# Mixer phase: fourth differential-attention head moved to the seven-product scheme, a right-side SBUF pool for attention operands, earlier operand loads and new interleaving paces

A Trainium2 kernel in Tile, reviewed for correctness before it was run.

## The reference

~~~python
import math
import jax, jax.numpy as jnp
from jax import lax
import numpy as np
D_MODEL = 2048
BATCH = 1
SEQ = 512
DEPTH = 1
GLA_HEADS = 4
GLA_DK = 128
GLA_DV = 256
GLA_RANK = 16
GLA_TAU = 16.0
GLA_CHUNK = 64
DIFF_HEADS = 4
DIFF_DQK = 128
DIFF_DV = 2 * DIFF_DQK
Q_BLOCK = 128
D_FF = 5632
CONV_W = 3
EPS = 1e-6
GLA_QK = GLA_HEADS * GLA_DK
GLA_V = GLA_HEADS * GLA_DV
DIFF_QK = DIFF_HEADS * 2 * DIFF_DQK
DIFF_V = DIFF_HEADS * DIFF_DV
MIX_WIDTH = GLA_V + DIFF_V
IN_SPLITS = (GLA_QK, GLA_QK, GLA_V, GLA_V, GLA_RANK, DIFF_QK, DIFF_QK, DIFF_V)
IN_COLS = sum(IN_SPLITS)
kernel_name = 'hybrid_gla_diffattn_convffn'
def rmsnorm(x, g):
    xf = x.astype(jnp.float32)
    y = xf * lax.rsqrt(jnp.mean(xf * xf, axis=-1, keepdims=True) + EPS)
    return (y * g.astype(jnp.float32)).astype(x.dtype)
def gla_chunked(q, k, v, log_a):
    B, S = q.shape[0], q.shape[1]
    n = S // GLA_CHUNK
    def to_chunks(t):
        t = t.astype(jnp.float32).reshape(B, n, GLA_CHUNK, GLA_HEADS, t.shape[-1])
        return jnp.transpose(t, (1, 0, 3, 2, 4))
    qc = to_chunks(q * (GLA_DK ** -0.5))
    kc, vc, ac = to_chunks(k), to_chunks(v), to_chunks(log_a)
    causal = jnp.tril(jnp.ones((GLA_CHUNK, GLA_CHUNK), dtype=bool))
    def step(state, inp):
        qi, ki, vi, ai = inp
        b = jnp.cumsum(ai, axis=2)
        o_inter = jnp.einsum('bhcd,bhde->bhce', qi * jnp.exp(b), state)
        diff = b[:, :, :, None, :] - b[:, :, None, :, :]
        decay = jnp.exp(jnp.where(causal[:, :, None], diff, -jnp.inf))
        scores = jnp.einsum('bhid,bhjd,bhijd->bhij', qi, ki, decay)
        o_intra = jnp.einsum('bhij,bhje->bhie', scores, vi)
        b_last = b[:, :, -1:, :]
        state = (jnp.exp(b_last[:, :, 0, :])[..., None] * state
                 + jnp.einsum('bhcd,bhce->bhde', ki * jnp.exp(b_last - b), vi))
        return state, o_inter + o_intra
    s0 = jnp.zeros((B, GLA_HEADS, GLA_DK, GLA_DV), jnp.float32)
    _, o = lax.scan(step, s0, (qc, kc, vc, ac))
    return jnp.transpose(o, (1, 0, 3, 2, 4)).reshape(B, S, GLA_HEADS, GLA_DV)
def diff_attention(q, k, v, lam):
    B, S = q.shape[0], q.shape[1]
    nb = S // Q_BLOCK
    slopes = jnp.asarray(2.0 ** (-8.0 * np.arange(1, DIFF_HEADS + 1) / DIFF_HEADS), jnp.float32)
    qb = jnp.transpose(q.reshape(B, nb, Q_BLOCK, DIFF_HEADS, 2, DIFF_DQK), (1, 0, 2, 3, 4, 5))
    k_pos = jnp.arange(S, dtype=jnp.int32)
    scale = DIFF_DQK ** -0.5
    def block(args):
        qi, bi = args
        q_pos = bi * Q_BLOCK + jnp.arange(Q_BLOCK, dtype=jnp.int32)
        dist = q_pos[:, None] - k_pos[None, :]
        bias = -slopes[:, None, None] * dist.astype(jnp.float32)
        s = jnp.einsum('bqhcd,bkhcd->bhcqk', qi, k,
                       preferred_element_type=jnp.float32) * scale + bias[None, :, None]
        s = jnp.where(dist >= 0, s, -jnp.inf)
        p = jax.nn.softmax(s, axis=-1)
        a = p[:, :, 0] - lam * p[:, :, 1]
        return jnp.einsum('bhqk,bkhe->bqhe', a, v.astype(jnp.float32))
    o = lax.map(block, (qb, jnp.arange(nb, dtype=jnp.int32)))
    return jnp.transpose(o, (1, 0, 2, 3, 4)).reshape(B, S, DIFF_HEADS, DIFF_DV)
def token_mixer(h, w_in, w_alpha_up, b_alpha, gla_norm, lambda_q1, lambda_k1,
                lambda_q2, lambda_k2, diff_norm, w_o, lambda_init):
    B, S, _ = h.shape
    proj = h @ w_in
    offs = np.cumsum((0,) + IN_SPLITS)
    gq, gk, gv, gg, ga, dq, dk, dv = [proj[..., int(offs[i]):int(offs[i + 1])]
                                      for i in range(len(IN_SPLITS))]
    log_a = jax.nn.log_sigmoid((ga @ w_alpha_up + b_alpha).astype(jnp.float32)) / GLA_TAU
    o_a = gla_chunked(gq.reshape(B, S, GLA_HEADS, GLA_DK), gk.reshape(B, S, GLA_HEADS, GLA_DK),
                      gv.reshape(B, S, GLA_HEADS, GLA_DV), log_a.reshape(B, S, GLA_HEADS, GLA_DK))
    gate = jax.nn.silu(gg.astype(jnp.float32)).reshape(B, S, GLA_HEADS, GLA_DV)
    o_a = (rmsnorm(o_a, gla_norm) * gate).reshape(B, S, GLA_V)
    f32 = jnp.float32
    lam = (jnp.exp(jnp.sum(lambda_q1.astype(f32) * lambda_k1.astype(f32)))
           - jnp.exp(jnp.sum(lambda_q2.astype(f32) * lambda_k2.astype(f32))) + lambda_init)
    o_b = diff_attention(dq.reshape(B, S, DIFF_HEADS, 2, DIFF_DQK),
                         dk.reshape(B, S, DIFF_HEADS, 2, DIFF_DQK),
                         dv.reshape(B, S, DIFF_HEADS, DIFF_DV), lam)
    o_b = (rmsnorm(o_b, diff_norm) * (1.0 - lambda_init)).reshape(B, S, DIFF_V)
    o = jnp.concatenate([o_a, o_b], axis=-1).astype(h.dtype)
    return o @ w_o
def conv_ffn(h, w_ffn_in, conv_w, conv_b, w_ffn_out):
    S = h.shape[1]
    up = h @ w_ffn_in
    a, b = up[..., :D_FF], up[..., D_FF:]
    a_pad = jnp.pad(a, ((0, 0), (CONV_W - 1, 0), (0, 0)))
    a = (conv_w[0] * a_pad[:, 0:S] + conv_w[1] * a_pad[:, 1:S + 1]
         + conv_w[2] * a_pad[:, 2:S + 2] + conv_b)
    return (jax.nn.gelu(a, approximate=True) * b) @ w_ffn_out
def setup_inputs(seed: int = 0) -> dict:
    key = jax.random.key(seed)
    ks = jax.random.split(key, 20)
    nrm = lambda k, shape: jax.random.normal(k, shape, jnp.float32)
    gain = lambda k, n: 1.0 + 0.1 * nrm(k, (DEPTH, n))
    return {
        'x': nrm(ks[0], (BATCH, SEQ, D_MODEL)),
        'attn_pre_norm': gain(ks[1], D_MODEL),
        'w_in': nrm(ks[2], (DEPTH, D_MODEL, IN_COLS)) * D_MODEL ** -0.5,
        'w_alpha_up': nrm(ks[3], (DEPTH, GLA_RANK, GLA_QK)) * GLA_RANK ** -0.5,
        'b_alpha': 0.1 * nrm(ks[4], (DEPTH, GLA_QK)),
        'gla_norm': gain(ks[5], GLA_DV),
        'lambda_q1': 0.1 * nrm(ks[6], (DEPTH, DIFF_DQK)),
        'lambda_k1': 0.1 * nrm(ks[7], (DEPTH, DIFF_DQK)),
        'lambda_q2': 0.1 * nrm(ks[8], (DEPTH, DIFF_DQK)),
        'lambda_k2': 0.1 * nrm(ks[9], (DEPTH, DIFF_DQK)),
        'diff_norm': gain(ks[10], DIFF_DV),
        'w_o': nrm(ks[11], (DEPTH, MIX_WIDTH, D_MODEL)) * MIX_WIDTH ** -0.5,
        'attn_post_norm': gain(ks[12], D_MODEL),
        'ffn_pre_norm': gain(ks[13], D_MODEL),
        'w_ffn_in': nrm(ks[14], (DEPTH, D_MODEL, 2 * D_FF)) * D_MODEL ** -0.5,
        'conv_w': nrm(ks[15], (DEPTH, CONV_W, D_FF)) * CONV_W ** -0.5,
        'conv_b': 0.02 * nrm(ks[16], (DEPTH, D_FF)),
        'w_ffn_out': nrm(ks[17], (DEPTH, D_FF, D_MODEL)) * D_FF ** -0.5,
        'ffn_post_norm': gain(ks[18], D_MODEL),
    }
def reference(x, attn_pre_norm, w_in, w_alpha_up, b_alpha, gla_norm, lambda_q1, lambda_k1,
              lambda_q2, lambda_k2, diff_norm, w_o, attn_post_norm, ffn_pre_norm, w_ffn_in,
              conv_w, conv_b, w_ffn_out, ffn_post_norm):
    for l in range(DEPTH):
        lambda_init = 0.8 - 0.6 * math.exp(-0.3 * l)
        h = rmsnorm(x, attn_pre_norm[l])
        m = token_mixer(h, w_in[l], w_alpha_up[l], b_alpha[l], gla_norm[l], lambda_q1[l],
                        lambda_k1[l], lambda_q2[l], lambda_k2[l], diff_norm[l], w_o[l], lambda_init)
        x = x + rmsnorm(m, attn_post_norm[l])
        h = rmsnorm(x, ffn_pre_norm[l])
        f = conv_ffn(h, w_ffn_in[l], conv_w[l], conv_b[l], w_ffn_out[l])
        x = x + rmsnorm(f, ffn_post_norm[l])
    return x
_drawn_inputs = setup_inputs
def setup_inputs(seed=0):
    import zlib
    import numpy as np
    out = dict(_drawn_inputs(seed))
    spreads = {}
    factors = {'conv_b': 4.942}
    for name, (base, spread) in spreads.items():
        noise = np.random.default_rng([zlib.crc32(name.encode()), seed]).standard_normal(out[name].shape)
        drawn = base * np.exp(spread * noise) if base else spread * noise
        out[name] = __import__('jax').numpy.asarray(drawn.astype(out[name].dtype))
    for name, factor in factors.items():
        out[name] = (out[name] * factor).astype(out[name].dtype)
    return out
~~~

## The kernel before

This version passed the check below.

Parts that the change does not touch are left out, as marked.

~~~python
import math
from contextlib import ExitStack
import concourse.bass as bass
import concourse.tile as tile
from concourse import mybir
from concourse.masks import make_identity
from concourse._compat import with_exitstack
F32 = mybir.dt.float32
F32R = mybir.dt.float32r
U8 = mybir.dt.uint8
AF = mybir.ActivationFunctionType
ALU = mybir.AluOpType
AX = mybir.AxisListType
PSUM = bass.MemoryType.PSUM
P = 128
D = 2048
S = 512
NT = S // P
KT = D // P
EPS = 1e-6
GH, GDK, GDV, RANK = 4, 128, 256, 16
TAU = 16.0
DH, DQK, DDV = 4, 128, 256
DFF = 5632
NF = DFF // P
LAMBDA_INIT = 0.8 - 0.6 * math.exp(0.0)
C_GQ, C_GK, C_GV, C_GG, C_GA, C_DQ, C_DK, C_DV = 0, 512, 1024, 2048, 3072, 3088, 4112, 5136
GR = 1024
LEVELS = [64, 32, 16, 8, 4, 2, 1]
STRASSEN_HEADS = 3
GLA_PACE, DIFF_PACE = 1.45, 0.68
@with_exitstack
def hybrid_layer(ctx: ExitStack, tc: tile.TileContext, x, attn_pre_norm, w_in, w_alpha_up, b_alpha,
                 gla_norm, lambda_q1, lambda_k1, lambda_q2, lambda_k2, diff_norm, w_o,
                 attn_post_norm, ffn_pre_norm, w_ffn_in, conv_w, conv_b, w_ffn_out,
                 ffn_post_norm, out):
    nc = tc.nc
# ... lines 38 to 46 left out
    ET = mybir.EngineType
    IN_ORDER = {ET.PE, ET.Activation, ET.DVE, ET.Pool}
# ... lines 49 to 53 left out
    small = ctx.enter_context(tc.tile_pool(name="small", bufs=8))
    const = ctx.enter_context(tc.tile_pool(name="const", bufs=1))
    psm = ctx.enter_context(tc.tile_pool(name="psm", bufs=4, space=PSUM))
    psa = ctx.enter_context(tc.tile_pool(name="psa", bufs=4, space=PSUM))
    wpool = ctx.enter_context(tc.tile_pool(name="w", bufs=6))
    ident = const.tile([P, P + 72], F32, name="ident")[:, :P]
    make_identity(nc, ident)
    nhalf = const.tile([P, 4], F32, name="nhalf")
    nc.vector.memset(nhalf, -0.5)
    lam = const.tile([P, 1], F32, name="lam")
    cols = const.tile([P, 4 + 4 * NF], F32, name="cols")
    ah = const.tile([P, NT, KT, P], F32R, name="ah")
    al = const.tile([P, NT, KT, P], F32R, name="al")
    def bank(pool=None):
        return (pool or psa).tile([P, 512], F32, name="bank", tag="bank")
    SHIFT = {0: 0, 64: 16, -64: 112}
    small_pools = []
    side = [64]
    def narrow_place():
        side[0] = -side[0]
        return side[0]
    fill = []
    pace = [0.0, 0.0]
    def step(n=None):
        pace[1] += pace[0]
        while pace[1] >= 1.0:
            pace[1] -= 1.0
            while fill:
                try:
                    next(fill[0])
# ... lines 84 to 86 left out
    def drain():
        while fill:
            for _ in fill.pop(0):
                pass
    def load(src, a):
        raw = wpool.tile([P, GR], F32, name="raw", tag="raw", bufs=4)
        dma(raw.rearrange("p (a b) -> p a b", a=a), src)
        return raw
    def granule(src, a, raw=None, spare=None, place=0):
        if raw is None:
            raw = load(src, a)
        if spare in small_pools:
            hi, lo = (spare.tile([P, GR], F32R, name=v, tag="split") for v in ("whi", "wlo"))
        else:
            o = SHIFT[place]
            hi, lo = ((spare or wpool).tile([P, GR + 128], F32R, name=v, tag="split")[:, o:o + GR]
# ... lines 103 to 107 left out
    def rsqrt_mean(ss, n, width=1):
        t = small.tile([P, width], F32, name="ms", tag="ms")
        nc.gpsimd.tensor_scalar(t, ss, 1.0 / n, EPS, ALU.mult, ALU.add)
        r = small.tile([P, width], F32, name="rs", tag="rs")
        nc.gpsimd.tensor_tensor(r, t, nhalf[:, :width], ALU.pow)
        return r
    def split(hi, lo, src):
        act(hi, src, AF.Copy)
        tt(lo, src, hi.bitcast(F32), ALU.subtract)
    def transpose_into_act(src, t, slot0, n):
        for g in range(0, n, 4):
            m = min(4, n - g)
            b = bank()
            for j in range(m):
                nc.tensor.transpose(b[:, j * P:(j + 1) * P], src[:, (g + j) * P:(g + j + 1) * P], ident)
            bv = b[:, :m * P].rearrange("p (k c) -> p k c", k=m)
            split(ah[:, t, slot0 + g:slot0 + g + m, :], al[:, t, slot0 + g:slot0 + g + m, :], bv)
    def bcast_row(tile_ap, row):
        dma(tile_ap, row.partition_broadcast(P))
    def mm_t(banks, g, w, t0, t1, first=0, last=KT // 4 - 1, tick=None):
        for n in range(2):
            for k in range(4):
# ... lines 130 to 132 left out
                o = banks[n][:, t0 * P:t1 * P].rearrange("p (t c) -> p t c", c=P)
                st, sp = k == 0 and g == first, k == 3 and g == last
                mm(o, wh, ah[:, t0:t1, kk, :], start=st, stop=False)
                mm(o, wh, al[:, t0:t1, kk, :], start=False, stop=False)
                mm(o, wl, ah[:, t0:t1, kk, :], start=False, stop=sp)
                if tick and k % 2:
                    tick()
    def proj_t(w3, col, emit, order=tuple(range(KT // 4)), tick=None):
        banks = [bank(psm) for _ in range(2)]
        for g in order:
            w = granule(w3[:, 4 * g:4 * g + 4, col:col + 256], 4)
            mm_t(banks, g, w, 0, NT, order[0], order[-1], tick)
            if g == order[-1]:
                for n in range(2):
                    emit(n, banks[n])
    def mm_n(banks, t, g, w, first=None, last=None):
        for k in range(2):
            s = 2 * g + k
            st = k == 0 and (g == 0 if first is None else first)
            sp = k == 1 and (g == KT // 2 - 1 if last is None else last)
            mm(banks[t], ah[:, t, s, :], w[0][:, k, :], start=st, stop=False)
            mm(banks[t], ah[:, t, s, :], w[1][:, k, :], start=False, stop=False)
            mm(banks[t], al[:, t, s, :], w[0][:, k, :], start=False, stop=sp)
    def proj_n(w3, col, emit, order=tuple(range(KT)), first=0, banks=None, seq=tuple(range(KT // 2)), upto=KT // 2,
               after=None, tick=None):
        if banks is None:
            banks = [bank(psm) for _ in range(NT)]
        for i in range(first, upto):
            g = seq[i]
            w = granule(w3[:, order[2 * g]:order[2 * g] + 2, col:col + 512], 2)
            for t in range(NT):
                mm_n(banks, t, g, w, i == 0, i == KT // 2 - 1)
                if i == KT // 2 - 1:
                    emit(t, banks[t])
                if tick:
                    tick()
            step()
            if after:
                after(i)
# ... lines 172 to 175 left out
    def load_t(src, a):
        raw = room["rt"].tile([P, GR], F32, name="rt", tag="rt", bufs=4)
        dma(raw.rearrange("p (a b) -> p a b", a=a), src)
        return raw
    class Unit:
        def __init__(self, a, block, prods, chain, out, narrow=True):
            self.narrow = narrow
            self.a, self.block, self.prods, self.chain, self.out = a, block, prods, chain, out
            self.banks, self.b22, self.t, self.x_done = {}, None, None, False
        def run(self, seg, op, raws):
            c = seg[0]
            if seg[1] == "0":
                self.banks[c] = self.chain(c)
            for g in range(2):
                turn[0] += 1
                hl = granule(None, self.a, raws[g], spare=sp3 if sp3 and turn[0] % 4 == 0 else None,
                             place=narrow_place() if self.narrow else 0)
                self.prods(self.banks[c], op, g, hl, seg[1] == "0")
                step()
        def more(self, raws, j):
            for g in range(2):
                nc.gpsimd.dma_start(out=raws[g].rearrange("p (a b) -> p a b", a=self.a),
                                    in_=self.block(0, j, g), accum_op=ALU.add)
        def ahead(self):
            self.e = [room["rt"].tile([P, GR], F32, name="rt", tag="rt", bufs=4) for _ in range(2)]
            self.begin()
            for g in range(2):
                dma(self.e[g].rearrange("p (a b) -> p a b", a=self.a), self.block(1, 1, g))
            self.more(self.e, 1)
        def begin(self):
            self.t = [load_t(self.block(0, 0, g), self.a) for g in range(2)]
        def x0(self):
            if self.t is None:
                self.begin()
            self.run("x0", "a11", self.t)
            self.more(self.t, 1)
        def all_x(self):
            self.x0()
            self.out("x0", self.banks["x"])
            self.x1()
            self.fetch()
            self.x_done = True
        def z0(self):
            if not self.x_done:
                self.out("x0", self.banks["x"])
            self.run("z0", "s5", self.t)
            self.out("z0", self.banks["z"])
        def fetch(self):
            self.b22 = [load(self.block(1, 1, g), self.a) for g in range(2)]
        def y0(self):
            if self.b22 is None:
                self.fetch()
            for g in range(2):
                tt(self.t[g], self.t[g], self.b22[g], ALU.add)
            self.run("y0", "s2", self.t)
            self.out("y0", self.banks["y"])
        def z1(self):
            self.run("z1", "s3", self.b22)
            if not self.x_done:
                self.e = self.b22
                self.more(self.e, 1)
            self.out("z1", self.banks["z"])
        def x1(self):
            self.b21 = [load(self.block(1, 0, g), self.a) for g in range(2)]
            self.run("x1", "a12", self.b21)
            self.out("x1", self.banks["x"])
        def y1(self):
            self.run("y1", "s7", self.e)
            self.out("y1", self.banks["y"])
            for g in range(2):
                tt(self.t[g], self.t[g], self.b21[g], ALU.add)
        def y2(self):
            self.run("y2", "a22", self.t)
            self.out("y2", self.banks["y"])
    NOW = dict(skip_group_check=True)
    HK = KT // 2
# ... lines 252 to 255 left out
    def up_room(pool):
        for n in ("s5", "s2", "s3"):
            up[n] = tuple(pool.tile([P, 2, HK, P], F32R, name=f"{n}{v}", bufs=1) for v in "hl")
    def up_prods(b, op, g, w, start):
        sh, sl = up[op]
        for n in range(2):
            o = b[:, 256 * n:256 * (n + 1)].rearrange("p (t c) -> p t c", c=P)
            for k in range(4):
                wh = w[0][:, k, n * P:(n + 1) * P]
                wl = w[1][:, k, n * P:(n + 1) * P]
                kk = 4 * g + k
                mm(o, wh, sh[:, :, kk, :], start=start and kk == 0 and n == 0, stop=False, **NOW)
                mm(o, wh, sl[:, :, kk, :], start=False, stop=False, **NOW)
                mm(o, wl, sh[:, :, kk, :], start=False, stop=kk == HK - 1, **NOW)
    def token_prods(b, op, g, w, start):
        sh, sl = up[op]
        for n in range(2):
            o = b[:, 256 * n:256 * (n + 1)]
            for k in range(4):
                kk = 4 * g + k
                wh, wl = (v[:, k, :] for v in w)
                mm(o, sh[:, n, kk, :], wh, start=start and kk == 0 and n == 0, stop=False, **NOW)
                mm(o, sh[:, n, kk, :], wl, start=False, stop=False, **NOW)
                mm(o, sl[:, n, kk, :], wh, start=False, stop=kk == HK - 1, **NOW)
    def seven(ch):
        return bank(psa if ch == "y" else psm)
# ... lines 282 to 302 left out
    dram = ctx.enter_context(tc.tile_pool(name="dram", bufs=1, space=bass.MemoryType.DRAM))
    gqd, gkd, bd, dqd, dkd = ([dram.tile([P, 2, S], F32, name=f"{n}{i}") for i in range(m)]
                              for n, m in (("gqd", 2), ("gkd", 2), ("bd", 2), ("dqd", 4), ("dkd", 4)))
    gvd, dvd = ([dram.tile([P, NT, 256], F32, name=f"{n}{h}") for h in range(4)] for n in ("gvd", "dvd"))
    dod = [dram.tile([P, 2, S], F32, name=f"dod{h}") for h in range(DH)]
    god = [dram.tile([P, NT, 512], F32, name=f"god{c}") for c in range(2)]
    sgd = [dram.tile([P, NT, 512], F32, name=f"sgd{c}") for c in range(2)]
    a21d = [dram.tile([P, 2, HK, P], F32, name=f"a21{v}") for v in "hl"]
    mixer = ExitStack()
    mx1 = mixer.enter_context(tc.tile_pool(name="mx1", bufs=1))
    start = ExitStack()
    sa = start.enter_context(tc.tile_pool(name="sa", bufs=2))
    small_pools.append(sa)
    def big8(name):
        return sa.tile([P, 2048], F32, name=name, tag="big8", bufs=5)
    def first_half(c):
        gb = big8("gb")
        jb = sa.tile([P, GR], F32, name="jb", bufs=1)
# ... lines 321 to 334 left out
        def square(t):
            ss = small.tile([P, 2], F32, name="ss2", tag="ss2", bufs=4)
            for i in range(2):
                act(jb, xts[t][:, H2[i]], AF.Square, accum_out=ss[:, i:i + 1])
            sm = small.tile([P, 1], F32, name="ss", tag="ss")
# ... lines 340 to 392 left out
        prods(3, 3)
        return banks
    with tc.manual_schedule(engines=IN_ORDER):
        banks = first_half(0)
    start.close()
    sums = ExitStack()
    so = sums.enter_context(tc.tile_pool(name="so", bufs=1, reuse_waits="tile"))
    room["rt"] = rq = sums.enter_context(tc.tile_pool(name="rq", bufs=4, reuse_waits="tile"))
    mb = sums.enter_context(tc.tile_pool(name="mb", bufs=2, reuse_waits="tile"))
    up_room(so)
    def pair_tile(name="u"):
        return mb.tile([P, 2, S], F32, name=name, tag="u", bufs=4)
    dist = mx1.tile([P, S], F32, name="dist")
    nc.gpsimd.iota(dist, [[-1, S]], base=S - P, channel_multiplier=1, allow_small_or_imprecise_dtypes=True)
    nc.gpsimd.affine_select(dist, dist, [[-1, S]], ALU.is_ge, 1e34, base=S - P, channel_multiplier=1)
    masks = mx1.tile([P, 8, 4 * 64], U8, name="masks")
    sets = [pair_tile("setup").rearrange("p n t -> p (n t)") for _ in range(2)]
    for li, hs in enumerate(LEVELS):
        nb = 64 // hs
        m = sets[1][:, 64 * li:64 * (li + 1)]
# ... lines 413 to 417 left out
    keep = mb.tile([P, S], F32, name="keep", bufs=1)
    nc.vector.memset(keep, 1.0)
    nc.vector.memset(keep.rearrange("p (c x) -> p c x", c=4)[:, :, 0:1], 0.0)
    gnb = mx1.tile([P, GDV], F32, name="gnb")
    bcast_row(gnb, gla_norm[0])
    dnb = mx1.tile([P, DDV], F32, name="dnb")
    bcast_row(dnb, diff_norm[0])
    ts(dnb, dnb, 1.0 - LAMBDA_INIT, None, ALU.mult)
    lt = sets[0][:, 0:512].rearrange("p (a d) -> p a d", a=4)
    for i, v in enumerate((lambda_q1, lambda_k1, lambda_q2, lambda_k2)):
        bcast_row(lt[:, i, :], v[0])
    lp = sets[0][:, 512:768].rearrange("p (a d) -> p a d", a=2)
    ltv = lt.rearrange("p (a b) d -> p a b d", b=2)
    tt(lp, ltv[:, :, 0, :], ltv[:, :, 1, :], ALU.mult)
    ls = small.tile([P, 2], F32, name="ls", tag="ls", bufs=1)
    nc.vector.reduce_sum(ls, lp, axis=AX.X)
    le = small.tile([P, 2], F32, name="le", tag="le", bufs=1)
# ... lines 435 to 451 left out
    def gv_out(t, b):
        if not gvs:
            gvs.extend(pair_tile("gvs").rearrange("p n (t e) -> p (n t) e", e=256) for _ in range(2))
        for e in range(2):
            act(gvs[e][:, t, :], b[:, 256 * e:256 * (e + 1)], AF.Copy)
        if t == NT - 1:
            for e in range(2):
                dma(gvd[e], gvs[e])
    gate_in = []
    def forget_in():
        gar = mb.tile([P, S], F32, name="gar", tag="qs", bufs=2)[:, :256].rearrange("p (k r) -> p k r", r=RANK)
        dma(gar, w_in3[:, :, C_GA:C_GA + RANK])
        gas = mb.tile([P, GR], F32R, name="gas", tag="u", bufs=4)[:, :KT * 48].rearrange("p (k r) -> p k r", r=48)
        nc.vector.memset(gas.bitcast(F32), 0.0)
        split(gas[:, :, 0:RANK], gas[:, :, 32:32 + RANK], gar)
        wup = mb.tile([P, S], F32, name="wup", tag="qs", bufs=2)[:48, :]
# ... lines 468 to 476 left out
        gaT = mb.tile([P, S], F32, name="gaT", tag="qs", bufs=2)[:48, :]
# ... lines 478 to 535 left out
    def mix_unit(cols2, dsts, prods, store=dma):
        st = {}
        T = [slice(0, 256), slice(256, 512)]
        by_token = prods is token_prods
        def block(i, j, g):
            return w_in3[:, HK * i + 4 * g:HK * i + 4 * g + 4, cols2[j]:cols2[j] + 256]
        def tile_of(j):
# ... lines 543 to 549 left out
        def copy():
            return mb.tile([P, 2, 256], F32, name="p1", tag="p1", bufs=2)
        def done(j):
            store(dsts[j], st[j])
        return Unit(4, block, prods, seven, quarters(quad, copy, done))
    units = [mix_unit((C_GQ + 256 * h, C_GK + 256 * h), (gqd[h], gkd[h]), up_prods) for h in range(2)]
    units += [mix_unit((C_GV + 512, C_GV + 768), gvd[2:4], token_prods)]
    units += [mix_unit((C_DV + 512 * g, C_DV + 512 * g + 256), dvd[2 * g:2 * g + 2], token_prods) for g in range(2)]
    units += [mix_unit((C_DQ + 256 * h, C_DK + 256 * h), (dqd[h], dkd[h]), up_prods,
                       dma_aside if h == STRASSEN_HEADS - 1 else dma) for h in range(STRASSEN_HEADS)]
    units[0].ahead()
    fill.append(mixer_sums())
    fill.append(forget_in())
    pace[0] = 2.5
    proj_n(w_in3, C_GV, gv_out, first=4, banks=banks)
    drain()
    for v, d in zip((ah, al), a21d):
        dma(d, v[:, 2:4, :HK, :].bitcast(F32))
    fill.append(s7_sums())
    pace[0], pace[1] = 0.5, 0.0
    for i, u in enumerate(units):
        nxt = units[i + 1] if i + 1 < len(units) else None
        if i == 0:
            u.all_x()
            u.z0()
        u.y0()
        u.z1()
        if i == 0:
            drain()
            for k, r in enumerate(s7raw):
                split(up["s7"][0][:, k], up["s7"][1][:, k], r)
        if not u.x_done:
            u.x1()
        u.y1()
        if i == 1:
            fill.append(forget_gate())
            pace[0], pace[1] = 0.25, 0.0
        if nxt is not None:
            nxt.x0()
            u.y2()
            nxt.z0()
        else:
            for v, d in zip((ah, al), a21d):
                nc.gpsimd.dma_start(out=v[:, 2:4, :HK, :].bitcast(F32), in_=d)
            u.y2()
    drain()
    sums.close()
    mc = mixer.enter_context(tc.tile_pool(name="mc", bufs=2, reuse_waits="tile"))
    def tg(name):
        return mc.tile([P, S], F32, name=name, tag="tg", bufs=4)
    def td(name):
        return mc.tile([P, S], F32, name=name, tag="td", bufs=5)
    def row(tag, src):
        t = mc.tile([P, S], F32, name=tag, tag=tag, bufs={"gr": 6, "dr": 8}[tag])
        dma(t, src)
        return t
    SG = GDK ** -0.5
    tails = []
    def gla_load(h):
        return [row("gr", v[h // 2][:, h % 2, :]) for v in (gqd, gkd, bd)]
    def gla_head(h, q, k, b):
        bc = b.rearrange("p (c x) -> p c x", c=4)
        v = "p (n x) -> p n x"
        eb = mc.tile([P, S], F32, name="eb", tag="eb", bufs=2)
        sc = mc.tile([P, 4, P], F32, name="sc", tag="sc", bufs=2)
        def decay(hs):
# ... lines 616 to 618 left out
            d = tg("d")
            dv = d.rearrange(v, n=nb)
            tt(dv[:, :, :hs], ref, bv[:, :, :hs], ALU.subtract)
            tt(dv[:, :, hs:], bv[:, :, hs:], ref, ALU.subtract)
            act(d, d, AF.Exp, scale=1.0 / TAU)
            return d
        def apply(hs, d):
            nb = S // (2 * hs)
            dv = d.rearrange(v, n=nb)
            qe = mc.tile([P, 256], F32, name="qe", tag="qe", bufs=2)
            stt(qe.rearrange(v, n=nb), dv[:, :, hs:], SG, q.rearrange(v, n=nb)[:, :, hs:], ALU.mult, ALU.mult)
            tt(dv[:, :, :hs], dv[:, :, :hs], k.rearrange(v, n=nb)[:, :, :hs], ALU.mult)
            return d, qe
        def level(li, hs, d, qe):
# ... lines 633 to 645 left out
        ds = [decay(hs) for hs in LEVELS[:2]]
        nxt = apply(LEVELS[0], ds.pop(0))
        yield
        for li, hs in enumerate(LEVELS):
            cur = nxt
            if li + 2 < len(LEVELS):
                ds.append(decay(LEVELS[li + 2]))
            if li + 1 < len(LEVELS):
                nxt = apply(LEVELS[li + 1], ds.pop(0))
            if li + 2 == len(LEVELS):
                vt = mc.tile([P, NT, GDV], F32, name="gv", tag="gv", bufs=1)
                dma(vt, gvd[h])
                qb = mc.tile([P, S], F32, name="qb", tag="qb", bufs=1)
                stt(qb, q, SG, eb, ALU.mult, ALU.mult)
                kd = tg("kd")
                tt(kd.rearrange("p (c x) -> p c x", c=4), bc[:, :, P - 1:P].to_broadcast([P, 4, P]), bc, ALU.subtract)
                act(kd, kd, AF.Exp, scale=1.0 / TAU)
                tt(kd, kd, k, ALU.mult)
            level(li, hs, *cur)
            yield
        tails.append(gla_tail(h, kd, qb, eb, sc, vt))
    def gla_tail(h, kd, qb, eb, sc, vt):
        kb = bank()
        for c in range(3):
            nc.tensor.transpose(kb[:, c * P:(c + 1) * P], kd[:, c * P:(c + 1) * P], ident)
        kT = mc.tile([P, S], F32, name="kT", tag="kT", bufs=1)
        act(kT[:, :3 * P], kb[:, :3 * P], AF.Copy)
        yield
        e0 = (h % 2) * GDV
        st = None
        for c in range(4):
            vc = vt[:, c, :]
            po = bank()
            if c:
                mm(po[:, :GDV], qb[:, c * P:(c + 1) * P], st, start=True, stop=False)
            mm(po[:, :GDV], sc[:, c, :], vc, start=c == 0, stop=True)
            ss = small.tile([P, 1], F32, name="ss", tag="ss")
            act(po[:, GDV:], po[:, :GDV], AF.Square, accum_out=ss)
            r = rsqrt_mean(ss, GDV)
            go = mc.tile([P, GDV], F32, name="go", tag="go", bufs=2)
            stt(go, po[:, :GDV], r, gnb, ALU.mult, ALU.mult)
            dma_aside(god[h // 2][:, c, e0:e0 + GDV], go)
            if c < 3:
                pk = bank()
                mm(pk[:, :GDV], kT[:, c * P:(c + 1) * P], vc, start=True, stop=True)
                ns = mc.tile([P, GDV], F32, name="st", tag="st", bufs=2)
                if c == 0:
                    nc.vector.tensor_copy(ns, pk[:, :GDV])
                else:
                    stt(ns, st, eb[:, c * P + P - 1:c * P + P], pk[:, :GDV], ALU.mult, ALU.add)
                st = ns
            yield
        heads_done[0] = h + 1
    SC = DQK ** -0.5
    qk, vs = {}, {}
    def diff_load(h):
        qk[h] = [[row("dr", d[h][:, n, :]) for n in range(2)] for d in (dqd, dkd)]
        vs[h] = mc.tile([P, NT, DDV], F32, name="dv", tag="dv", bufs=2)
        dma(vs[h], dvd[h])
    def probs(h, qb):
        slope = 2.0 ** (-8.0 * (h + 1) / DH)
        q, k = qk[h]
        nk = (qb + 1) * P
        ps, ls = [], []
        for c in range(2):
            sb = bank()
            mm(sb[:, :nk], q[c][:, qb * P:(qb + 1) * P], k[c][:, :nk], start=True, stop=True)
            s = td("s")
            stt(s[:, :nk], dist[:, S - nk:], -slope / SC, sb[:, :nk], ALU.mult, ALU.add)
            mxv = small.tile([P, 1], F32, name="mxv", tag="mxv")
            nc.vector.reduce_max(mxv, s[:, :nk], axis=AX.X)
            nm = small.tile([P, 1], F32, name="nm", tag="nm")
            ts(nm, mxv, -SC, None, ALU.mult)
            l = small.tile([P, 1], F32, name="l", tag="l")
            act(s[:, :nk], s[:, :nk], AF.Exp, bias=nm, scale=SC, accum_out=l)
            r = small.tile([P, 1], F32, name="rl", tag="rl")
# ... lines 722 to 724 left out
        r2 = small.tile([P, 1], F32, name="r2", tag="r2")
# ... lines 726 to 728 left out
        return ps[0]
    def turned(h, qb, p):
        nk = (qb + 1) * P
        tb = bank()
        for j in range(qb + 1):
            nc.tensor.transpose(tb[:, j * P:(j + 1) * P], p[:, j * P:(j + 1) * P], ident)
        aT = td("aT")
        act(aT[:, :nk], tb[:, :nk], AF.Copy)
        return aT
    def values(h, qb, aT):
        po = bank()
        for j in range(qb + 1):
            mm(po[:, :DDV], aT[:, j * P:(j + 1) * P], vs[h][:, j, :], start=j == 0, stop=j == qb)
        ss = small.tile([P, 1], F32, name="ss", tag="ss")
        act(po[:, DDV:], po[:, :DDV], AF.Square, accum_out=ss)
        r = rsqrt_mean(ss, DDV)
        on = mc.tile([P, DDV], F32, name="on", tag="on", bufs=2)
        stt(on, po[:, :DDV], r, dnb, ALU.mult, ALU.mult)
        return on
    def store(h, qb, on):
# ... lines 749 to 751 left out
        o = mc.tile([P, 2, P], F32, name="do", tag="do", bufs=2)
        act(o, ob[:, :2 * P].rearrange("p (j c) -> p j c", j=2), AF.Copy)
        dma(dod[h][:, :, qb * P:(qb + 1) * P], o)
        if qb == NT - 1:
            heads_done[2] = h + 1
    heads_done = [0, STRASSEN_HEADS, 0]
    gla_in = {0: gla_load(0)}
    diff_load(0)
    def gla_chain():
        for h in range(GH):
            if h + 1 < GH:
                gla_in[h + 1] = gla_load(h + 1)
            old = list(tails)
            tails.clear()
            for _ in gla_head(h, *gla_in[h]):
                for g in old:
                    next(g, None)
                yield
            for g in old:
                for _ in g:
                    yield
        yield from tails[0]
    def diff_chain():
        todo = [(h, qb) for h in range(DH) for qb in range(NT)]
        held = [None] * 3
        while todo or any(held):
            for j, f in enumerate((store, values, turned)):
                if held[j]:
                    at, r = held[j]
                    r = f(*at, r)
                    held[j] = None
                    if j:
                        held[j - 1] = at, r
                if j == 1:
                    yield
            if todo and todo[0][0] < heads_done[1]:
                h, qb = todo.pop(0)
                if h not in qk:
                    diff_load(h)
                held[2] = (h, qb), probs(h, qb)
                if qb == NT - 2 and h + 1 < heads_done[1]:
                    diff_load(h + 1)
            yield
    chains = {"gla": [gla_chain(), GLA_PACE / 4, 0.0], "diff": [diff_chain(), DIFF_PACE / 2, -0.5]}
    def advance(n):
        if n in chains and next(chains[n][0], 0) == 0:
            del chains[n]
    def tick():
        for n, c in list(chains.items()):
            c[2] += c[1]
            if c[2] >= 1.0:
                c[2] -= 1.0
                advance(n)
        if turns:
            turns.pop(0)()
    turns = []
    def stage_qk(dsts, col, h, order=tuple(range(4))):
        def emit(n, b):
            t = mc.tile([P, S], F32, name="qs", tag="sg", bufs=3)
            act(t, b, AF.Copy)
            dma(dsts[h][:, n, :], t)
        proj_t(w_in3, col + 256 * h, emit, order, tick)
    def gate(c):
        def emit(t, b):
            sg = mc.tile([P, S], F32, name="sg", tag="sg", bufs=3)
            act(sg, b, AF.Sigmoid)
            tt(sg, sg, b, ALU.mult)
            dma(sgd[c][:, t, :], sg)
        return emit
    def gla_rows(c):
        while heads_done[0] < 2 * c + 2:
            advance("gla")
        at = []
        def fetch(t):
            sg = mc.tile([P, S], F32, name="sg", tag="sg", bufs=3)
            dma(sg, sgd[c][:, t, :])
            o = mc.tile([P, S], F32, name="ro", tag="ro", bufs=2)
            dma(o, god[c][:, t, :])
            tt(o, o, sg, ALU.mult)
            at.append(o)
        def run(t):
            if t > 1:
                transpose_into_act(at[t - 2], t - 2, 8 + 4 * c, 4)
            if t < NT:
                fetch(t)
        turns.extend(lambda t=t: run(t) for t in range(NT + 2))
    def reload(h):
        while heads_done[2] <= h:
            advance("diff")
        for n in range(2):
            src = row("dr", dod[h][:, n, :])
            split(ah[:, :, 2 * h + n, :], al[:, :, 2 * h + n, :], src.rearrange("p (t c) -> p t c", c=P))
    def after_gate(i):
        if i in (5, 6):
            reload(i - 5)
        if i == 7:
            gla_rows(0)
    def after_out(i):
        if i == 1:
            reload(2)
        if i == 2:
            gla_rows(1)
    LATE = (4, 5, 6, 7, 0, 1, 2, 3)
    FIRST = (0, 1, 4, 5, 2, 6, 7, 3)
    order = [(s + 8) % 16 for s in range(KT)]
    with tc.manual_schedule(engines={ET.PE}):
        for h in range(STRASSEN_HEADS, DH):
            late = (2, 3, 0, 1) if h == STRASSEN_HEADS else (0, 1, 2, 3)
            stage_qk(dqd, C_DQ, h, late)
            stage_qk(dkd, C_DK, h)
            heads_done[1] = h + 1
        proj_n(w_in3, C_GG, gate(0), seq=LATE, tick=tick)
        proj_n(w_in3, C_GG + 512, gate(1), after=after_gate, tick=tick)
        banks = proj_n(w_o3, 0, None, order, seq=FIRST, upto=7, after=after_out, tick=tick)
        while chains:
            tick()
    reload(DH - 1)
    mixer.close()
    x1d = [dram.tile([P, D], F32, name=f"x1d{t}") for t in range(NT)]
    wo = ExitStack()
    sp2 = wo.enter_context(tc.tile_pool(name="sp2", bufs=8, reuse_waits="tile"))
    small_pools.append(sp2)
    wp = wo.enter_context(tc.tile_pool(name="wo", bufs=1, reuse_waits="tile"))
    g1 = wp.tile([P, D], F32, name="g1")
    m = [wp.tile([P, D], F32, name=f"m{t}") for t in range(NT)]
    g2 = wp.tile([P, D], F32, name="g2")
    bcast_row(g1, attn_post_norm[0])
    ssm = [wp.tile([P, 4], F32, name=f"ssm{t}") for t in range(NT)]
# ... lines 880 to 883 left out
    for c in range(3):
        here = dict(first=7, banks=banks, seq=FIRST) if c == 0 else {}
        proj_n(w_o3, 512 * c, lambda t, b, c=c: evac_m(c, t, b), order, **here)
        if c == 0:
            bcast_row(g2, ffn_pre_norm[0])
    def to_ffn():
        banks = [bank(psm) for _ in range(NT)]
        w, wa, wb, xr, rs = {}, {}, {}, {}, {}
        def weights(g):
# ... lines 893 to 896 left out
        def evac(t):
            xr[t] = wp.tile([P, D], F32, name="xr", tag="xr", bufs=2)
            dma(xr[t], x2[t * P:(t + 1) * P, :])
            evac_m(3, t, banks[t])
            ss = small.tile([P, 1], F32, name="ss", tag="ss")
# ... lines 902 to 906 left out
        def square(t):
            ss = small.tile([P, 1], F32, name="ss", tag="ss")
# ... lines 909 to 919 left out
        for g in range(KT // 2):
            weights(g)
        for t in range(NT):
            prods(t, 0)
        prods(0, 1, 2, 3, 4, 5, 6, 7)
# ... lines 925 to 976 left out
    NG = NF // 4
    rp = ctx.enter_context(tc.tile_pool(name="rp", bufs=4, reuse_waits="tile"))
    fp = ctx.enter_context(tc.tile_pool(name="fa", bufs=2, reuse_waits="tile"))
    sums = ExitStack()
    so = sums.enter_context(tc.tile_pool(name="so", bufs=1, reuse_waits="tile"))
    ud0 = dram.tile([P, 4, S], F32, name="ud0")
    SN = ("a11", "a12", "a22", "s5", "s2", "s7", "s3")
    sd = [{n: dram.tile([P, 2, S], F32, name=f"sd{c}{n}") for n in SN} for c in range(NG // 2)]
    def pair_tile():
        return fp.tile([P, 2, S], F32, name="u", tag="u", bufs=6)
# ... lines 987 to 1049 left out
    def up_unit(gi, br):
        col0 = DFF * br + 512 * gi
        T = [slice(0, 256), slice(256, 512)]
        st = {}
        def block(i, j, g):
            return w_f3[:, HK * i + 4 * g:HK * i + 4 * g + 4, col0 + 256 * j:col0 + 256 * (j + 1)]
        def quad(half, j):
# ... lines 1057 to 1059 left out
        def copy():
            return fp.tile([P, 2, 256], F32, name="p1", tag="p1", bufs=2)
# ... lines 1062 to 1076 left out
    def token_sums(gi, u0, u1):
        c, i = (gi - 1) // 2, (gi - 1) % 2
        T = [slice(0, 256), slice(256, 512)]
        a11, a21, a12, a22 = u0[:, :, T[0]], u0[:, :, T[1]], u1[:, :, T[0]], u1[:, :, T[1]]
        def put(n, src):
            dma(sd[c][n][:, i, :].rearrange("p (n t) -> p n t", n=2), src)
        def add(n, x, y, op):
            t = fp.tile([P, 2, 256], F32, name=n, tag="p1" if gi == NG - 1 and n in ("s7", "s3") else "sum", bufs=2)
# ... lines 1085 to 1098 left out
    def stage(c, n):
        raw = staged[c, n] = ff.tile([P, GR], F32, name="st", tag="st", bufs=4)
# ... lines 1101 to 1119 left out
    def down_unit(c, cb):
        def block(i, j, g):
            gi = 2 * c + 1 + g
            col = 1024 * cb + 512 * j
# ... lines 1124 to 1136 left out
    for i, u in enumerate(ups):
# ... lines 1138 to 1143 left out
        if nxt is None:
            sums.close()
            ff = ctx.enter_context(tc.tile_pool(name="ff", bufs=2, reuse_waits="tile"))
# ... lines 1147 to 1171 left out
    accp = [ff.tile([P, D // 2], F32, name=f"accp{j}", bufs=1) for j in range(2)]
    acc = [None, None] + [[ff.tile([P, D // 2], F32, name=f"acc{t}", tag=f"acc{t}{b}", bufs=1) for b in range(2)]
# ... lines 1174 to 1177 left out
    ssf = [small.tile([P, 4], F32, name=f"ssf{t}", tag=f"ssf{t}", bufs=1) for t in range(NT)]
# ... lines 1179 to 1214 left out
    def ffn_out_weights(gi, c):
        return [granule(w_y3[:, 4 * gi + 2 * q:4 * gi + 2 * q + 2, 512 * c:512 * (c + 1)], 2,
                        spare=sp3 if (c, q) == (3, 1) else None) for q in range(2)]
    def ffn_out_part(us, gr, t, c):
        b = bank()
        for k in range(4):
# ... lines 1221 to 1228 left out
    def gain(t, c, eng):
        a = quarter(acc[t], c)
        jk = fp.tile([P, S], F32, name="jk6", tag="p1", bufs=2)
        act(jk, a, AF.Square, accum_out=ssf[t][:, c:c + 1])
        eng.tensor_tensor(a, a, quarter(g3, c), ALU.mult)
    def last_group(gi, us):
# ... lines 1235 to 1259 left out
        with tc.manual_schedule(engines=IN_ORDER):
            gr = [ffn_out_weights(gi, c) for c in (2, 3)]
            for t in range(NT):
# ... lines 1263 to 1270 left out
                ss = small.tile([P, 1], F32, name="ss", tag="ss")
# ... lines 1272 to 1275 left out
    for q, at in enumerate(((3, 1), (0, 0))):
        raw = ff.tile([P, GR], F32, name="st", tag="st", bufs=4)
# ... lines 1278 to 1283 left out
_INS = ['x', 'attn_pre_norm', 'w_in', 'w_alpha_up', 'b_alpha', 'gla_norm', 'lambda_q1', 'lambda_k1',
        'lambda_q2', 'lambda_k2', 'diff_norm', 'w_o', 'attn_post_norm', 'ffn_pre_norm', 'w_ffn_in',
        'conv_w', 'conv_b', 'w_ffn_out', 'ffn_post_norm']
_OUTS = [((1, 512, 2048), 'float32')]
def kernel(**inputs):
# ... lines 1289 to 1295 left out
    for name in _INS:
        a = _np.ascontiguousarray(inputs[name])
        arrays[f"in_{name}_dram"] = a
        args.append(nc.dram_tensor(f"in_{name}_dram", a.shape, _mybir.dt.from_np(a.dtype), kind="ExternalInput").ap())
    for i, (shape, dtype) in enumerate(_OUTS):
        dt = _mybir.dt.from_np(_np.dtype(dtype))
        args.append(nc.dram_tensor(f"out_{i}_dram", shape, dt, kind="ExternalOutput").ap())
# ... lines 1303 to 1308 left out
~~~

## The change

All four differential heads now get their q and k from the seven-product units, so the plain projection of the last head goes away. The sums `s5`, `s2` and `s3` sit in a pool on the right side of SBUF that closes once the last unit has used them. A new pool `ga` takes that space, so the first GLA and differential operands load while the last three products still run. With fewer ticks left, the two chains run at higher paces, and the row reloads before the output projection start earlier.

~~~diff
--- before.py
+++ after.py
@@ -26,10 +26,10 @@
 LAMBDA_INIT = 0.8 - 0.6 * math.exp(0.0)
 C_GQ, C_GK, C_GV, C_GG, C_GA, C_DQ, C_DK, C_DV = 0, 512, 1024, 2048, 3072, 3088, 4112, 5136
 GR = 1024
 LEVELS = [64, 32, 16, 8, 4, 2, 1]
-STRASSEN_HEADS = 3
-GLA_PACE, DIFF_PACE = 1.45, 0.68
+STRASSEN_HEADS = 4
+GLA_PACE, DIFF_PACE = 2.15, 0.95
 @with_exitstack
 def hybrid_layer(ctx: ExitStack, tc: tile.TileContext, x, attn_pre_norm, w_in, w_alpha_up, b_alpha,
                  gla_norm, lambda_q1, lambda_k1, lambda_q2, lambda_k2, diff_norm, w_o,
                  attn_post_norm, ffn_pre_norm, w_ffn_in, conv_w, conv_b, w_ffn_out,
@@ -144,8 +144,10 @@
             mm_t(banks, g, w, 0, NT, order[0], order[-1], tick)
             if g == order[-1]:
                 for n in range(2):
                     emit(n, banks[n])
+            if tick is None:
+                step()
     def mm_n(banks, t, g, w, first=None, last=None):
         for k in range(2):
             s = 2 * g + k
             st = k == 0 and (g == 0 if first is None else first)
@@ -180,9 +182,9 @@
     class Unit:
         def __init__(self, a, block, prods, chain, out, narrow=True):
             self.narrow = narrow
             self.a, self.block, self.prods, self.chain, self.out = a, block, prods, chain, out
-            self.banks, self.b22, self.t, self.x_done = {}, None, None, False
+            self.banks, self.b22, self.b21, self.t, self.x_done = {}, None, None, None, False
         def run(self, seg, op, raws):
             c = seg[0]
             if seg[1] == "0":
                 self.banks[c] = self.chain(c)
@@ -234,10 +236,13 @@
             if not self.x_done:
                 self.e = self.b22
                 self.more(self.e, 1)
             self.out("z1", self.banks["z"])
+        def fetch21(self):
+            self.b21 = [load(self.block(1, 0, g), self.a) for g in range(2)]
         def x1(self):
-            self.b21 = [load(self.block(1, 0, g), self.a) for g in range(2)]
+            if self.b21 is None:
+                self.fetch21()
             self.run("x1", "a12", self.b21)
             self.out("x1", self.banks["x"])
         def y1(self):
             self.run("y1", "s7", self.e)
@@ -395,12 +400,14 @@
     with tc.manual_schedule(engines=IN_ORDER):
         banks = first_half(0)
     start.close()
     sums = ExitStack()
-    so = sums.enter_context(tc.tile_pool(name="so", bufs=1, reuse_waits="tile"))
+    early = ExitStack()
+    so = early.enter_context(tc.tile_pool(name="so", bufs=1, side="right", reuse_waits="tile"))
     room["rt"] = rq = sums.enter_context(tc.tile_pool(name="rq", bufs=4, reuse_waits="tile"))
     mb = sums.enter_context(tc.tile_pool(name="mb", bufs=2, reuse_waits="tile"))
     up_room(so)
+    so.tile([P, 120], F32, name="pad", bufs=1)
     def pair_tile(name="u"):
         return mb.tile([P, 2, S], F32, name=name, tag="u", bufs=4)
     dist = mx1.tile([P, S], F32, name="dist")
     nc.gpsimd.iota(dist, [[-1, S]], base=S - P, channel_multiplier=1, allow_small_or_imprecise_dtypes=True)
@@ -566,21 +573,39 @@
     for v, d in zip((ah, al), a21d):
         dma(d, v[:, 2:4, :HK, :].bitcast(F32))
     fill.append(s7_sums())
     pace[0], pace[1] = 0.5, 0.0
+    qk, vs, gla_in = {}, {}, {}
+    def row(tag, src):
+        t = ga.tile([P, S], F32, name=tag, tag=tag, bufs={"gr": 6, "dr": 8}[tag])
+        dma(t, src)
+        return t
+    def gla_load(h):
+        return [row("gr", v[h // 2][:, h % 2, :]) for v in (gqd, gkd, bd)]
+    def diff_load(h):
+        qk[h] = [[row("dr", d[h][:, n, :]) for n in range(2)] for d in (dqd, dkd)]
+        vs[h] = ga.tile([P, NT, DDV], F32, name="dv", tag="dv", bufs=2)
+        dma(vs[h], dvd[h])
     for i, u in enumerate(units):
         nxt = units[i + 1] if i + 1 < len(units) else None
         if i == 0:
             u.all_x()
             u.z0()
         u.y0()
         u.z1()
+        if nxt is None:
+            early.close()
+            ga = mixer.enter_context(tc.tile_pool(name="ga", bufs=2, side="right", reuse_waits="tile"))
+            u.fetch21()
+            gla_in[0] = gla_load(0)
         if i == 0:
             drain()
             for k, r in enumerate(s7raw):
                 split(up["s7"][0][:, k], up["s7"][1][:, k], r)
         if not u.x_done:
             u.x1()
+        if nxt is None:
+            diff_load(0)
         u.y1()
         if i == 1:
             fill.append(forget_gate())
             pace[0], pace[1] = 0.25, 0.0
@@ -598,16 +623,10 @@
     def tg(name):
         return mc.tile([P, S], F32, name=name, tag="tg", bufs=4)
     def td(name):
         return mc.tile([P, S], F32, name=name, tag="td", bufs=5)
-    def row(tag, src):
-        t = mc.tile([P, S], F32, name=tag, tag=tag, bufs={"gr": 6, "dr": 8}[tag])
-        dma(t, src)
-        return t
     SG = GDK ** -0.5
     tails = []
-    def gla_load(h):
-        return [row("gr", v[h // 2][:, h % 2, :]) for v in (gqd, gkd, bd)]
     def gla_head(h, q, k, b):
         bc = b.rearrange("p (c x) -> p c x", c=4)
         v = "p (n x) -> p n x"
         eb = mc.tile([P, S], F32, name="eb", tag="eb", bufs=2)
@@ -652,11 +671,11 @@
                 ds.append(decay(LEVELS[li + 2]))
             if li + 1 < len(LEVELS):
                 nxt = apply(LEVELS[li + 1], ds.pop(0))
             if li + 2 == len(LEVELS):
-                vt = mc.tile([P, NT, GDV], F32, name="gv", tag="gv", bufs=1)
+                vt = ga.tile([P, NT, GDV], F32, name="gv", tag="gv", bufs=1)
                 dma(vt, gvd[h])
-                qb = mc.tile([P, S], F32, name="qb", tag="qb", bufs=1)
+                qb = ga.tile([P, S], F32, name="qb", tag="qb", bufs=1)
                 stt(qb, q, SG, eb, ALU.mult, ALU.mult)
                 kd = tg("kd")
                 tt(kd.rearrange("p (c x) -> p c x", c=4), bc[:, :, P - 1:P].to_broadcast([P, 4, P]), bc, ALU.subtract)
                 act(kd, kd, AF.Exp, scale=1.0 / TAU)
@@ -696,13 +715,8 @@
                 st = ns
             yield
         heads_done[0] = h + 1
     SC = DQK ** -0.5
-    qk, vs = {}, {}
-    def diff_load(h):
-        qk[h] = [[row("dr", d[h][:, n, :]) for n in range(2)] for d in (dqd, dkd)]
-        vs[h] = mc.tile([P, NT, DDV], F32, name="dv", tag="dv", bufs=2)
-        dma(vs[h], dvd[h])
     def probs(h, qb):
         slope = 2.0 ** (-8.0 * (h + 1) / DH)
         q, k = qk[h]
         nk = (qb + 1) * P
@@ -754,17 +768,15 @@
         dma(dod[h][:, :, qb * P:(qb + 1) * P], o)
         if qb == NT - 1:
             heads_done[2] = h + 1
     heads_done = [0, STRASSEN_HEADS, 0]
-    gla_in = {0: gla_load(0)}
-    diff_load(0)
     def gla_chain():
         for h in range(GH):
-            if h + 1 < GH:
-                gla_in[h + 1] = gla_load(h + 1)
             old = list(tails)
             tails.clear()
-            for _ in gla_head(h, *gla_in[h]):
+            for n, _ in enumerate(gla_head(h, *gla_in[h])):
+                if n == 2 and h + 1 < GH:
+                    gla_in[h + 1] = gla_load(h + 1)
                 for g in old:
                     next(g, None)
                 yield
             for g in old:
@@ -806,15 +818,15 @@
             turns.pop(0)()
     turns = []
     def stage_qk(dsts, col, h, order=tuple(range(4))):
         def emit(n, b):
-            t = mc.tile([P, S], F32, name="qs", tag="sg", bufs=3)
+            t = ga.tile([P, S], F32, name="qs", tag="sg", bufs=3)
             act(t, b, AF.Copy)
             dma(dsts[h][:, n, :], t)
         proj_t(w_in3, col + 256 * h, emit, order, tick)
     def gate(c):
         def emit(t, b):
-            sg = mc.tile([P, S], F32, name="sg", tag="sg", bufs=3)
+            sg = ga.tile([P, S], F32, name="sg", tag="sg", bufs=3)
             act(sg, b, AF.Sigmoid)
             tt(sg, sg, b, ALU.mult)
             dma(sgd[c][:, t, :], sg)
         return emit
@@ -822,20 +834,22 @@
         while heads_done[0] < 2 * c + 2:
             advance("gla")
         at = []
         def fetch(t):
-            sg = mc.tile([P, S], F32, name="sg", tag="sg", bufs=3)
+            sg = ga.tile([P, S], F32, name="sg", tag="sg", bufs=3)
             dma(sg, sgd[c][:, t, :])
             o = mc.tile([P, S], F32, name="ro", tag="ro", bufs=2)
             dma(o, god[c][:, t, :])
             tt(o, o, sg, ALU.mult)
             at.append(o)
-        def run(t):
-            if t > 1:
-                transpose_into_act(at[t - 2], t - 2, 8 + 4 * c, 4)
-            if t < NT:
-                fetch(t)
-        turns.extend(lambda t=t: run(t) for t in range(NT + 2))
+        def run(i):
+            if i % 2 == 0:
+                t = i // 2
+                if t > 1:
+                    transpose_into_act(at[t - 2], t - 2, 8 + 4 * c, 4)
+                if t < NT:
+                    fetch(t)
+        turns.extend(lambda i=i: run(i) for i in range(2 * NT + 3))
     def reload(h):
         while heads_done[2] <= h:
             advance("diff")
         for n in range(2):
@@ -843,15 +857,14 @@
             split(ah[:, :, 2 * h + n, :], al[:, :, 2 * h + n, :], src.rearrange("p (t c) -> p t c", c=P))
     def after_gate(i):
         if i in (5, 6):
             reload(i - 5)
-        if i == 7:
+        if i == 6:
             gla_rows(0)
     def after_out(i):
         if i == 1:
+            gla_rows(1)
             reload(2)
-        if i == 2:
-            gla_rows(1)
     LATE = (4, 5, 6, 7, 0, 1, 2, 3)
     FIRST = (0, 1, 4, 5, 2, 6, 7, 3)
     order = [(s + 8) % 16 for s in range(KT)]
     with tc.manual_schedule(engines={ET.PE}):
@@ -862,9 +875,9 @@
             heads_done[1] = h + 1
         proj_n(w_in3, C_GG, gate(0), seq=LATE, tick=tick)
         proj_n(w_in3, C_GG + 512, gate(1), after=after_gate, tick=tick)
         banks = proj_n(w_o3, 0, None, order, seq=FIRST, upto=7, after=after_out, tick=tick)
-        while chains:
+        while chains or turns:
             tick()
     reload(DH - 1)
     mixer.close()
     x1d = [dram.tile([P, D], F32, name=f"x1d{t}") for t in range(NT)]
~~~

## The check

The check is the build for the chip, then a run in the instruction-level simulator with its race detector on. The run must end, and the outputs must be finite and agree with the reference within bounds. The ways it can end:

A. it passes
B. a data race: two accesses to the same memory (SBUF, PSUM or DRAM) that nothing orders, a PSUM bank conflict among them
C. a semaphore race: a wait that different increments can meet, or an increment or clear that is not ordered with a wait and can change what the wait sees
D. deadlock or hang: instructions wait on each other for ever, whether the build finds the cycle, the simulator stops, or the run times out
E. NaN or inf turns up in an output or on the way
F. wrong values: finite, but they differ from the reference by more than the check allows
G. a read of memory that was never written or still holds another tile's data, or an access out of bounds
H. the build refuses the kernel: no space, an operand or instruction that the hardware rules do not allow, or a check of the builder such as low-precision accumulation
I. the chip stops the program with an error

## The review, before the run

**Early close of `so`.** `early.close()` runs after the last unit's `z1`. `up_room` puts only `s5`, `s2` and `s3` in `so`. The last unit's `z0` ran in the previous trip, and `y0` and `z1` have just been traced. What remains is `x1` on `a12`, `y1` on `s7` and `y2` on `a22`. `s7` appears to live in the `ah[:, 2:4, :HK, :]` quarter, which is saved to `a21d` and restored before `y2`. Nothing visible reads `so` after the close. `ga` carries `reuse_waits="tile"`, so its loads wait for the reads of the old tiles.

**Space.** `so` holds six 8 KiB tiles, 49152 bytes, plus a 480-byte pad. `ga` holds `gr` 12, `dr` 16, `dv` 8, `gv` 4, `qb` 2 and `sg` 6 KiB, also 49152 bytes. The `mc` phase keeps its old total. The sums phase grows only by the pad. The visible pools of that phase, without `small`, come to about 209.9 kB of about 212,800 bytes, so the margin is thin but seems to exist. The pad tile is never written; it should take no slot and need no wait.

**Pool order.** `so` and then `ga` are on the right; `mx1`, `rq`, `mb` and then `mc` are on the left. Each side closes last-in first-out.

**Loads moved ahead of `drain()`.** This place deserves the least trust. `gla_load(0)` reads `bd[0]`, which `forget_gate` fills at pace 0.25.
- There are now nine units. From its start after unit 1's `y1` to unit 8's `z1` there are 6 + 6·14 + 4 = 94 steps, so 23 advances.
- The old version gave about 21 advances before its drain, and only the first pair of heads is needed here. The generator body is not shown, but half of it should be done by then.
- `gqd[0]`, `gkd[0]`, `dqd[0]`, `dkd[0]` and `dvd[0]` are complete several units earlier.

**`raw` slots.** `b22` and `b21` use two each of four. `fetch21` only moves the load ahead of the attention loads.

**`dr`, eight slots.** The differential chain has made floor(−0.5 + 0.475·n) advances after n ticks.
- At `after_gate(5)` n is 56, so 26 advances have been made.
- Item 11, the last `probs` of head 2, is issued at advance 24. `reload(0)` and `reload(1)` therefore take head 2's slots, with no accessor still to come.
- `reload(2)` comes after 72 ticks, 33 advances. Head 3's last `probs` is at 32 and head 2's last store at 29.

**`gr`, six slots.** `gla_load(h+1)` at `n == 2` reuses head h−1's slots, whose last readers were already traced. `gv` and `qb` with one buffer are safe: the old tail has issued its last chunk after five advances, before level 5 writes the new tiles.

**Turns and `ah`.** `gla_rows` now adds 11 turns.
- The first set starts after gate step 6. Four turns fall in step 7 and only fetch. The last transpose is turn 10, the third tick of output step 1. Slots 8 to 11 are first read at step 2 (`FIRST[2] = 4`).
- The gate's own reads of slots 8 to 11 ended at step 5.
- The second set starts after output step 1 and ends at the third tick of step 4. Slots 12 to 15 are first read at step 5.
- `ro` never has more than two live tiles. `while chains or turns` covers leftovers.

**`heads_done`.** GLA heads 0 and 1 are done at advance 22, against 32 made. All four are done at 38, against 38 made at `after_out(1)`, and the `while` loop forces any shortfall.

**PSUM.** Banks and accumulation groups keep their shape. The in-order PE stream still has each bank evacuated by instructions traced earlier.

**`step()` in `proj_t`.** It acts only where `tick is None`, in code not shown. With `fill` empty it does nothing. If a sums generator is pending there, it interleaves earlier, with dependencies still tracked. A generator that overwrites `ah` there would give wrong values; nothing shown suggests one.

**Numerics.** Head 3 uses the same split products as heads 0 to 2, which passed.

Chances: A 80%, B 2%, C 1%, D 5%, E 1%, F 3%, G 4%, H 4%, I 0%.

Forecast: A.

## The result

The version passed the check. It also gave the right result on a Trainium2 chip.

## Which parts matter

Each of these was run through the same check:

- the change without its part at lines 810 to 826 (from `t = mc.tile([P, S], F32, name="qs", tag="sg", bufs=3)`) of the kernel before: passed the check

## Why

The version passed, so no risky reuse went wrong in that run. The counts below come from the code.

**The early close of `so`.** `run` hands its sums to the products by name: `"a11"`, `"s5"`, `"s2"`, `"s3"`, `"a12"`, `"s7"`, `"a22"`. The last unit's `z0` (`"s5"`) is traced in the trip before. Its `y0` (`"s2"`) and `z1` (`"s3"`) stand just above `early.close()`. Only `"a12"`, `"s7"` and `"a22"` remain, and `up_room` puts none of them in `so`. Closing one call earlier, before `u.z1()`, would have left `"s3"` products reading a freed pool (not run).

**Pool sides.** `so` now has `side="right"` and its own stack, so it can close while `rq` and `mb` stay open on the other side. `ga` follows in the same place with `reuse_waits="tile"`. `so` takes 6 × 8192 + 480 = 49,632 bytes and `ga` takes 49,152. The visible pools of the sums phase add up to about 209.9 kB without `small`. The Trainium skill's SBUF page gives about 208 KiB as usable, 212,992 bytes, so the space is thin but the build took it.

**Loads before the final `drain()`.** `gla_in[0] = gla_load(0)` reads `bd[0]`. Its producer is most likely the generator queued by `fill.append(forget_gate())`, whose body is not printed. From that append to the last `z1` there are 6 + 6·14 + 4 = 94 visible calls of `step()`. At pace 0.25 that is 23 advances. Had the write of `bd[0]` been traced after the load, the load would have read DRAM nobody had written. The pass shows that it was not so; the spare advances cannot be counted from the printed lines.

**`raw`, four slots.** `b22` lives on as `self.e` until `y1`, and `fetch21` takes the other two. The loads that follow `fetch21` draw from `ga`, so nothing visible in the rest of this unit asks for a fifth.

**`dr`, eight slots.** Item k of the differential chain has its `probs` at advance 2k + 2.
- At `after_gate(5)`, 56 ticks give 26 advances; head 2's last `probs` was at 24.
- At `after_out(1)`, 72 ticks give 33 advances; head 3's last `probs` was at 32, one advance earlier.

`reload` itself only waits for `heads_done[2]`, the stores of its own head. At a lower `DIFF_PACE` a row load could have asked for a slot whose last reader stood later in the code (not run).

**`ah` slots refilled by turns.** Each `gla_rows` call adds 11 turns, and token t is transposed at turn 2t + 4. The first set starts after gate step 6, when the gate's products on slots 8 to 11 are past (step 5). It ends at the third tick of output step 1; those slots are read from step 2. The second set ends at the third tick of step 4; slots 12 to 15 are read from step 5.

`mm_n` reads one token at a time, so a start one step later would still put each write before its read. Two steps later, token 0 would be multiplied before it was replaced, giving finite wrong values (not run).

**The `sg` tiles.** Without the part at lines 810 to 826 these tiles stay in `mc`, and the check still passes. Their move to `ga` is therefore not what correctness rests on.

**Not settled.** The evidence does not say why the 480-byte `pad` tile is there. Nor does it show which `proj_t` calls reach the new `step()`, or whether the higher paces save time.

## On a chip

The version also gave the right result on a Trainium2 chip, so the result seen there is not in doubt. Agreement in the simulator and a right result on the chip do not cover every timing of the early loads and the accumulating DMAs: the Trainium skill's page on DMA bandwidth and descriptors says that another write landing between an accumulate's read and its write of the same bytes is lost, and that the earlier DMA's semaphore must be waited for. No speed is shown.

## The review in hindsight

The review was right. The deciding step was to list the products left after `z1`: "What remains is `x1` on `a12`, `y1` on `s7` and `y2` on `a22`". That closes the most daring part of the change, the pool freed in the middle of a unit. The second step was to count ticks against advances for the reuse of `dr`: 26 against 24 and 33 against 32. It also matched the end of each set of 11 turns with the first step that reads the slots.

It rightly gave least trust to the load of `bd[0]` before `drain()`. There the count of 23 advances is sound. The sentence "half of it should be done by then" is an estimate about a body that is not printed, and the review says so; the run closed the point.

The treatment of `ah` is right, and on the safe side. The review compares turns with whole projection steps. `mm_n` reads `ah[:, t, s, :]` token by token with a tick between tokens, so the true margin is about one step wider than that comparison shows. This did not affect the forecast. The pad is both counted as 480 bytes and said to take no slot; the conclusion holds either way.

## What to carry to other kernels

When a pool is closed early so that another can take its bytes, list by name the operands of every instruction still to be traced and check that none lives in the closed pool. When paces or the number of ticks change, recount for each reused slot and each refilled buffer which reader or writer has been traced by then; here one margin was a single advance. A load moved ahead of a drain needs its producer traced before it.
